# A change to a kernel

A Trainium2 kernel in Tile. Each change is traced through the code before it is run; then its result is given, and at the end why.

## The reference

~~~python
import numpy as np
def setup_inputs():
    n_experts, capacity, hidden, expert_hidden = 8, 256, 512, 2048
    return {
        "x": np.random.randn(n_experts, capacity, hidden).astype(np.float32),
        "w1": np.random.randn(n_experts, hidden, expert_hidden).astype(np.float32),
        "w2": np.random.randn(n_experts, expert_hidden, hidden).astype(np.float32),
        "b1": np.random.randn(n_experts, expert_hidden).astype(np.float32),
        "b2": np.random.randn(n_experts, hidden).astype(np.float32),
    }
def reference(x: np.ndarray, w1: np.ndarray, w2: np.ndarray,
              b1: np.ndarray, b2: np.ndarray) -> np.ndarray:
    h = np.matmul(x, w1) + b1[:, np.newaxis, :]
    h = np.maximum(h, 0)
    return (np.matmul(h, w2) + b2[:, np.newaxis, :]).astype(np.float32)
import numpy as _np_drawn
_drawn = setup_inputs
def setup_inputs():
    _np_drawn.random.seed(5911908)
    return _drawn()
~~~

## The kernel

This version passes the check below.

~~~python
from contextlib import ExitStack
import concourse.bass as bass
import concourse.tile as tile
from concourse import bass_utils, mybir
from concourse._compat import with_exitstack
@with_exitstack
def kernel_body(
    ctx: ExitStack,
    tc: tile.TileContext,
    x: bass.AP,
    w1: bass.AP,
    w2: bass.AP,
    b1: bass.AP,
    b2: bass.AP,
    out: bass.AP,
):
    nc = tc.nc
    fp32 = mybir.dt.float32
    fp16 = mybir.dt.float16
    relu = mybir.ActivationFunctionType.Relu
    PE = mybir.EngineType.PE
    E, T, H = x.shape
    M = w1.shape[2]
    P = 128
    nTB = T // P
    nKC = H // P
    nJ = M // P
    half = nJ // 2
    FIRST = 12
    B = 32
    nB = P // B
    LAG = 3
    NW = 3
    NPH = 4
    GROUPS = {0: 4, 4: 2}
    HALVED = (E - 2, E - 1)
    X_LOADS = {2: 2, 4: 4}
    group_of = {first + i: (first, n) for first, n in GROUPS.items() for i in range(n)}
    def sbuf(name, shape, dtype):
        return ctx.enter_context(nc.sbuf_tensor(name, shape, dtype))
    def sem(name):
        return ctx.enter_context(nc.semaphore(name=name))
    ones1 = sbuf("ones1", [1, P], fp16)
    warm = sbuf("warm", [1, P], fp16)
    b2_sb = sbuf("b2_sb", [1, (LAG + E) * H], fp16)
    b1_rows = sbuf("b1_rows", [E * nB, M // nB], fp32)
    b1T = sbuf("b1T", [P, nJ * B + nB - 1], fp32)
    w1_sb = sbuf("w1_sb", [P, NW * nKC * M], fp16)
    w2_sb = sbuf("w2_sb", [P, NW * nJ * H], fp16)
    xT = sbuf("xT", [P, 2 * nKC * T], fp16)
    hT = sbuf("hT", [P, (LAG + 1) * nJ * T], fp16)
    x32 = [sbuf(f"x32_{e}", [P, nTB, H], fp32) for e in range(2)]
    x16 = {}
    for e in range(2):
        x16[e] = (sbuf(f"x_{e}", [P, nTB, H], fp16), 0, nTB)
    x_group = {}
    for first, n in X_LOADS.items():
        R = n * T // P
        x_group[first] = sbuf(f"x_{first}", [P, R, H], fp16)
        for i in range(n):
            x16[first + i] = (x_group[first], i * (P // n), R)
    results = {}
    for first, n in GROUPS.items():
        t = sbuf(f"out_{first}", [P, n * nTB, H], fp32)
        for i in range(n):
            results[first + i] = t
    results[E - 2], results[E - 1] = x32
    ph = ctx.enter_context(nc.psum_tensor("ph", [P, NPH, H], fp32))
    po = ctx.enter_context(nc.psum_tensor("po", [P, 2 * nTB * H], fp32))
    landed = {}
    def load(engine, key, **kw):
        landed[key] = sem(f"d_{key}")
        engine.dma_start(**kw).then_inc(landed[key], 16)
    s_b1 = sem("b1T")
    s_xT = sem("xT")
    s_ph = sem("ph")
    s_credit = sem("ph_free")
    s_po = sem("po")
    s_out = [sem(f"out{tb}") for tb in range(nTB)]
    s_go = sem("weights")
    s_last = sem("last_stores")
    nc.vector.sem_inc(s_last, 16 * len(HALVED))
    def transposes(e):
        t, p0, R = x16[e]
        n = R // nTB
        if e >= 2:
            first = max(f for f in X_LOADS if f <= e)
            nc.vector.wait_ge(landed[f"x{first}"], 16)
            nc.vector.wait_ge(s_ph, nJ * (e - 1))
        mine = xT[:, e % 2 * nKC * T : (e % 2 + 1) * nKC * T].rearrange("p (kc t) -> p kc t", kc=nKC)
        last = None
        for g in range(T // R // B):
            src = t[p0 + B * g : p0 + B * (g + 1)]
            for b in range(nB):
                block = src[:, :, b * (H // nB) : (b + 1) * (H // nB)].rearrange(
                    "p (n tb) (i kc) -> p tb kc n i", tb=nTB, kc=nKC)
                dst = mine[b * B : (b + 1) * B].rearrange(
                    "p kc (tb g i n) -> p tb g kc n i", tb=nTB, i=B, n=n)
                if n == 1:
                    last = nc.vector.transpose(out=dst[:, :, g, :, 0, :], in_=block[:, :, :, 0, :])
                    continue
                for tb in range(nTB):
                    last = nc.vector.transpose(out=dst[:, tb, g], in_=block[:, tb])
        return last
    nc.vector.memset(ones1[:], 1.0)
    tc.keep_in_program_order(nc.scalar.activation(out=warm[:], in_=ones1[:], func=relu))
    tc.keep_in_program_order(nc.scalar.dma_start(
        out=b1_rows[:], in_=b1.rearrange("e (b i) -> (e b) i", b=nB)))
    for e in range(2):
        nc.sync.dma_start(out=x32[e][:], in_=x[e].rearrange("(p tb) h -> p tb h", tb=nTB))
    nc.vector.tensor_copy(out=x16[0][0][:], in_=x32[0][:])
    transposes(0)
    tc.keep_in_program_order(nc.scalar.copy(out=x16[1][0][:], in_=x32[1][:]))
    section = ctx.enter_context(ExitStack())
    by_hand = section.enter_context(tc.tile_critical(
        sync_engine=mybir.EngineType.SP, no_gpsimd_drain=True))
    def load_x(first):
        n = X_LOADS[first]
        R = n * T // P
        load(nc.gpsimd, f"x{first}", out=x_group[first][:],
             in_=x[first : first + n].rearrange("e (p r) h -> (e p) r h", r=R))
    def load_w1(e):
        if e >= NW:
            nc.gpsimd.wait_ge(s_ph, nJ * (e - NW + 1))
        at = e % NW * nKC * M
        load(nc.gpsimd, f"w1_{e}",
             out=w1_sb[:, at : at + nKC * M].rearrange("p (kc m) -> p kc m", kc=nKC),
             in_=w1[e].rearrange("(p kc) m -> p kc m", kc=nKC))
    def load_w2(e):
        if e >= NW:
            nc.gpsimd.wait_ge(s_po, nTB * (e - NW + 1))
        dst = w2_sb[:, e % NW * nJ * H : (e % NW + 1) * nJ * H].rearrange("p (j h) -> p j h", j=nJ)
        src = w2[e].rearrange("(p j) h -> p j h", j=nJ)
        cuts = (0, FIRST, nJ) if e in HALVED else (0, nJ)
        for lo, hi in zip(cuts, cuts[1:]):
            load(nc.gpsimd, f"w2_{e}_{lo}", out=dst[:, lo:hi], in_=src[:, lo:hi])
    def flush(first):
        n = GROUPS[first]
        for tb in range(nTB):
            nc.gpsimd.wait_ge(s_out[tb], first + n)
        load(nc.gpsimd, f"out{first}", in_=results[first][:],
             out=out[first : first + n].rearrange("e (p r) h -> (e p) r h", r=n * nTB))
    load_w1(0)
    load(nc.gpsimd, "b2", out=b2_sb[:, LAG * H :],
         in_=b2.rearrange("e h -> (e h)").rearrange("(o f) -> o f", o=1))
    for s in range(1, E + LAG - 1):
        if s < E:
            if s in X_LOADS:
                load_x(s)
            load_w1(s)
        if s >= LAG:
            load_w2(s - LAG)
    load_w2(E - 1)
    tc.wait_critical_data_deps()
    for first in GROUPS:
        flush(first)
    nc.vector.sem_inc(s_last, -16 * len(HALVED))
    nc.vector.sem_inc(s_xT, 1)
    for b in range(nB):
        turned = nc.vector.transpose(
            out=b1T[b * B : (b + 1) * B, nB - 1 - b : nB - 1 - b + nJ * B],
            in_=b1_rows[:].rearrange("r (i j) -> r j i", j=nJ),
        )
    turned.then_inc(s_b1, 1)
    def evict(e, tb):
        engine = nc.vector if tb else nc.scalar
        copy = nc.vector.tensor_copy if tb else nc.scalar.copy
        first, n = group_of.get(e, (e, 1))
        rows = P // n
        at = (e - first) * rows
        engine.wait_ge(s_po, nTB * e + tb + 1)
        for k in range(n):
            bank = (e % 2 * nTB + tb) * H
            last = copy(out=results[e][at : at + rows, k * nTB + tb, :],
                        in_=po[k * rows : (k + 1) * rows, bank : bank + H])
        last.then_inc(s_out[tb], 1)
    for s in range(E + LAG):
        if s + 1 < E:
            transposes(s + 1).then_inc(s_xT, 1)
        if s >= LAG:
            evict(s - LAG, 1)
    nc.scalar.wait_ge(s_b1, 1)
    for s in range(E + LAG):
        if s < E:
            split = group_of.get(s, (s, 1))[1]
            if s > LAG:
                nc.scalar.wait_ge(s_po, nTB * (s - LAG))
            for j in range(nJ):
                mine = hT[:, s % (LAG + 1) * nJ * T : (s % (LAG + 1) + 1) * nJ * T]
                bias_at = j * B + s * nB + nB - 1
                nc.scalar.wait_ge(s_ph, nJ * s + j + 1)
                nc.scalar.activation(
                    out=mine.rearrange("p (tb j k i) -> p j tb k i", tb=nTB, j=nJ, k=split)[:, j],
                    in_=ph[:, j % NPH, 0:T].rearrange("p (tb i k) -> p tb k i", tb=nTB, k=split),
                    func=relu,
                    bias=b1T[:, bias_at : bias_at + 1],
                    scale=1.0,
                ).then_inc(s_credit, 1)
        if s >= LAG:
            evict(s - LAG, 0)
    for first in GROUPS:
        nc.scalar.wait_ge(landed[f"out{first}"], 16)
    def go(key, n=1):
        nc.sync.wait_ge(landed[key], 16)
        nc.sync.sem_inc(s_go, n)
    def store(e, p0, p1, engine):
        dst = out[e].rearrange("(p r) h -> p r h", r=nTB)
        engine.dma_start(out=dst[p0:p1], in_=results[e][p0:p1]).then_inc(s_last, 16)
    for s in range(E + LAG):
        if s == 0:
            nc.sync.wait_ge(landed["b2"], 16)
        if s < E:
            nc.sync.wait_ge(s_xT, s + 1)
            go(f"w1_{s}")
        e = s - LAG
        if e >= 2:
            for tb in range(nTB):
                nc.sync.wait_ge(s_out[tb], e - 1)
        if e >= 0 and e not in HALVED:
            go(f"w2_{e}_0", 2 * nTB)
        elif e == E - 2:
            go(f"w2_{e}_0")
            go(f"w2_{e}_{FIRST}", 2 * nTB - 1)
        elif e == E - 1:
            go(f"w2_{e}_0")
            for tb in range(nTB):
                nc.sync.wait_ge(s_out[tb], e)
            store(E - 2, 0, P, nc.sync)
            go(f"w2_{e}_{FIRST}", 2 * nTB - 1)
    for tb in range(nTB):
        nc.sync.wait_ge(s_out[tb], E)
    store(E - 1, 0, P, nc.sync)
    nc.tensor.sem_inc(s_credit, NPH)
    def take(s, n=1):
        nc.tensor.wait_ge(s, n).then_inc(s, -n)
    def at(value, most):
        return nc.tensor.snap(value.with_bounds(min_val=0, max_val=most))
    with nc.Fori(0, E + LAG, 1, engines=[PE]) as s:
        nc.tensor.wait_ge(s_credit, NPH)
        w_at = at(s % NW * (nKC * M), (NW - 1) * nKC * M)
        with nc.tensor.If(s < E):
            x_at = at(s % 2 * (nKC * T), nKC * T)
            take(s_go)
            with nc.Fori(w_at, w_at + nJ, half, engines=[PE]) as w_from:
                w_from = w_from.with_bounds(min_val=0, max_val=(NW - 1) * nKC * M + half)
                for j in range(half):
                    for kc in range(nKC):
                        last = nc.tensor.matmul(
                            ph[:, j % NPH, 0:T],
                            w1_sb[:, bass.ds(w_from + (kc * M + j), P, nJ)],
                            xT[:, bass.ds(x_at + kc * T, T)],
                            start=(kc == 0),
                            stop=(kc == nKC - 1),
                        )
                        if kc == 0:
                            last.wait_op(s_credit, j + 1, "sem-ge")
                    last.then_inc(s_ph, 1)
                nc.tensor.sem_inc(s_credit, -half)
        with nc.tensor.If(s >= LAG):
            t_at = at((s + 1) % (LAG + 1) * (nTB * H), LAG * nTB * H)
            with nc.Fori(t_at, t_at + nTB * H, H, engines=[PE]) as t:
                t = t.with_bounds(min_val=0, max_val=((LAG + 1) * nTB - 1) * H)
                nc.tensor.wait_ge(s_go, 1)
                bank = po[:, bass.ds((t % (2 * nTB * H)).with_bounds(min_val=0, max_val=(2 * nTB - 1) * H), H)]
                nc.tensor.matmul(bank, ones1[:], b2_sb[:, bass.ds(s * H, H)],
                                 start=True, stop=False)
                for j in range(nJ):
                    if j == FIRST:
                        nc.tensor.wait_ge(s_go, 2)
                    last = nc.tensor.matmul(
                        bank,
                        hT[:, bass.ds(t * (nJ * P // H) + j * P, P)],
                        w2_sb[:, bass.ds(w_at + j * H, H)],
                        start=False,
                        stop=(j == nJ - 1),
                    )
                last.then_inc(s_po, 1)
                nc.tensor.sem_inc(s_go, -2)
    section.close()
    landing = nc.sync.nop().wait_op(s_last, 16 * len(HALVED), "sem-ge")
    tc.add_manual_dep(landing.ins, by_hand.name, mybir.DependencyInfo(
        mybir.DependencyClass.NoSync, mybir.DependencyReason.DATA), reason="behind the section")
_INS = ['x', 'w1', 'w2', 'b1', 'b2']
_OUTS = [((8, 256, 512), 'float32')]
def kernel(**inputs):
    import numpy as _np
    import concourse.bacc as _bacc
    import concourse.tile as _tile
    from concourse import mybir as _mybir
    from concourse.bass_utils import run_bass_kernel_spmd as _run
    nc = _bacc.Bacc("TRN2", target_bir_lowering=False, num_devices=1)
    arrays, args = {}, []
    for name in _INS:
        a = _np.ascontiguousarray(inputs[name])
        if a.dtype.kind in "iu":
            a = a.astype(_np.int64)
        arrays[f"in_{name}_dram"] = a
        args.append(nc.dram_tensor(f"in_{name}_dram", a.shape, _mybir.dt.from_np(a.dtype), kind="ExternalInput").ap())
    for i, (shape, dtype) in enumerate(_OUTS):
        dt = _mybir.dt.from_np(_np.dtype(dtype))
        args.append(nc.dram_tensor(f"out_{i}_dram", shape, dt, kind="ExternalOutput").ap())
    with _tile.TileContext(nc) as tc:
        kernel_body(tc, *args)
    r = _run(nc, [arrays], core_ids=[0])
    got = tuple(r.results[0][f"out_{i}_dram"] for i in range(len(_OUTS)))
    return got[0]
~~~

## The check

Each version is built for the chip and then run in the instruction-level simulator with its race detector on. The run must end, and the outputs must be finite and agree with the reference within bounds. A version can fail by a data race, a semaphore race, a deadlock, NaN or inf, wrong values, a read of memory that it has not written, or a refusal by the build. The simulator fills memory that was never written with NaN and refuses most reads of bytes that still belong to an earlier tile. Tile gives a tile its slot at its first write; tiles of one tag take their slots in the order in which the code first writes them, while other ready work may be reordered; a deadlock over slots is found when the kernel is built.

## Change 1, to the kernel above

~~~diff
--- before.py
+++ after.py
@@ -162,23 +162,21 @@
             in_=b1_rows[:].rearrange("r (i j) -> r j i", j=nJ),
         )
     turned.then_inc(s_b1, 1)
-    def evict(e, tb):
-        engine = nc.vector if tb else nc.scalar
-        copy = nc.vector.tensor_copy if tb else nc.scalar.copy
+    def evict(e, tb, engine, copy, lo=0, hi=H):
         first, n = group_of.get(e, (e, 1))
         rows = P // n
         at = (e - first) * rows
         engine.wait_ge(s_po, nTB * e + tb + 1)
         for k in range(n):
             bank = (e % 2 * nTB + tb) * H
-            last = copy(out=results[e][at : at + rows, k * nTB + tb, :],
-                        in_=po[k * rows : (k + 1) * rows, bank : bank + H])
+            last = copy(out=results[e][at : at + rows, k * nTB + tb, lo:hi],
+                        in_=po[k * rows : (k + 1) * rows, bank + lo : bank + hi])
         last.then_inc(s_out[tb], 1)
     for s in range(E + LAG):
         if s + 1 < E:
             transposes(s + 1).then_inc(s_xT, 1)
         if s >= LAG:
-            evict(s - LAG, 1)
+            evict(s - LAG, 1, nc.vector, nc.vector.tensor_copy, hi=H // 2 if s - LAG == E - 1 else H)
     nc.scalar.wait_ge(s_b1, 1)
     for s in range(E + LAG):
         if s < E:
@@ -197,7 +195,8 @@
                     scale=1.0,
                 ).then_inc(s_credit, 1)
         if s >= LAG:
-            evict(s - LAG, 0)
+            evict(s - LAG, 0, nc.scalar, nc.scalar.copy)
+    evict(E - 1, 1, nc.scalar, nc.scalar.copy, lo=H // 2)
     for first in GROUPS:
         nc.scalar.wait_ge(landed[f"out{first}"], 16)
     def go(key, n=1):
@@ -228,7 +227,7 @@
             store(E - 2, 0, P, nc.sync)
             go(f"w2_{e}_{FIRST}", 2 * nTB - 1)
     for tb in range(nTB):
-        nc.sync.wait_ge(s_out[tb], E)
+        nc.sync.wait_ge(s_out[tb], E + tb)
     store(E - 1, 0, P, nc.sync)
     nc.tensor.sem_inc(s_credit, NPH)
     def take(s, n=1):
~~~

### Trace

1. The diff, in order.
   - Hunk 1: `evict` takes `engine`, `copy`, `lo`, `hi`. It slices `results[e][..., lo:hi]` and `po[..., bank + lo : bank + hi]`.
   - Hunk 1, vector loop: `evict(s - LAG, 1, ...)` has `hi=H // 2` only when `s - LAG == E - 1`.
   - Hunk 2, scalar loop: `evict(s - LAG, 0, ...)` names its engine. After the loop comes `evict(E - 1, 1, nc.scalar, nc.scalar.copy, lo=H // 2)`.
   - Hunk 3: the last SP wait becomes `nc.sync.wait_ge(s_out[tb], E + tb)`.
   - Touched: `po`, `x32[1]` (which is `results[7]`), `s_po` (waits only) and `s_out[1]`.

2. Constants: E=8, T=256, H=512, M=2048, P=128, nTB=2, nJ=16, LAG=3. `po` is [128, 2048] fp32, 8192 bytes per partition, or four 2 KiB banks. `ph` is [128, 4, 512] fp32, the other four banks. All eight banks are taken, so each `po` slot of 512 columns is exactly one bank.

3. Parameters on the unchanged trips. At s=3 the vector call is `evict(0, 1)` with lo=0 and hi=512: first=0, n=4, rows=32, at=0, `bank` = 512, four copies, wait `s_po >= 2`. These are the old slices. At s=8, e=5: `group_of[5]` = (4, 2), rows=64, at=64, bank = 3*512 = 1536, wait `s_po >= 12`. The scalar calls keep tb=0 with the full width. Nothing differs from the old code on these trips.

4. Last trip, s=10, e=7. `group_of.get(7, (7, 1))` gives n=1, rows=128, at=0. `bank` = (1*2+1)*512 = 1536. The vector reads `po[0:128, 1536:1792]` into `results[7][0:128, 1, 0:256]`. The scalar call reads `po[0:128, 1792:2048]` into `results[7][0:128, 1, 256:512]`. Together they cover the 512 columns, without overlap in SBUF. Shapes agree at [128, 256], and fp32 PSUM reads are legal on both engines.

5. Is `results[7]` free to be written? `results[E - 2], results[E - 1] = x32`, so it is `x32[1]`, read by `nc.scalar.copy(out=x16[1][0][:], in_=x32[1][:])` before the section. Expert 1's transposes read `x16[1]`, and `s_po` = 16 lies far behind `s_xT`. The added scalar write waits for `s_po` = 16 too. The bytes are free.

6. Counts of `s_out[1]`. Vector adds 1 per expert, 8 in all; scalar adds 1, so the total is 9. The final SP wait for tb=1 is E+1 = 9, reachable only with both halves done. For tb=0 it is 8, and scalar makes 8 increments. `store(E - 1, 0, P, nc.sync)` therefore starts behind all three evictions.

7. Can the scalar increment meet another wait on `s_out[1]` early? The remaining waits are flush at 4 and 6, and SP at e-1 (up to 6) and at e=7. The scalar increment needs `s_po >= 16`. PE cannot pass `nc.tensor.wait_ge(s_go, 2)` for expert 7 until SP runs `go(f"w2_{e}_{FIRST}", 2 * nTB - 1)`, which follows `nc.sync.wait_ge(s_out[tb], e)` with e=7. So seven vector increments are already in before the scalar one. The gpsimd waits at 4 and 6 were attainable from vector increments alone. No wait can be satisfied by the wrong increment, and the semaphore suspicion does not stand.

8. Does the added scalar wait hang? It asks `s_po >= 16`. PE produces 2*8 = 16 increments, and its last tb needs neither the vector nor the scalar half of expert 7. The following `landed["out..."]` waits come from flushes at `s_out` values 4 and 6. Every wait has a producer that does not depend on it.

9. Who orders the two reads of bank 3 of `po`? Vector has `engine.wait_ge(s_po, 16)` and then a copy of columns 1536:1792. Scalar has `wait_ge(s_po, 15)` with a copy from bank 2 (columns 1024:1536), then `wait_ge(s_po, 16)` and a copy of columns 1792:2048. Both are in byte range 6144 to 8191 of `po`, one 2 KiB bank, on all four quadrants.

10. Could program flow keep them apart? Between s_po=15 and s_po=16 PE runs one bias matmul plus 16 matmuls of 512 columns. At the Trainium skill's (TensorE) warm rate of roughly 131 to 216 ns each, that is over 2 µs. The scalar copy of bank 2 takes on the order of 0.6 µs, so scalar is normally parked at the wait for 16. Vector finished `evict(6, 1)` before SP's go and is parked there too. One increment of `s_po` releases both.

11. Is a read beside a read harmful? The Trainium skill (PSUM) says two different engines on the same bank and 32-partition quadrant at once raise `PSUM_COLLISION`, explicitly including a ScalarE read with a VectorE read and including disjoint columns; colliding readers mostly get wrong data. The old code avoided it: tb=0 on scalar used even banks, tb=1 on vector used odd banks. Here nothing but the shared wait relates the two.

12. Would the section's surroundings serialize it? The code lies inside `tc.tile_critical(...)`, where synchronization is written by hand; the printed lines hold no semaphore from vector to scalar between the halves. SP's wait for 9 comes after both. The order is missing.

13. Other places. PE makes no later write into bank 3, since expert 7 tb=1 is its last group. No SBUF is added. The new scalar copy reads `po` that PE has completed, since `last.then_inc(s_po, 1)` is on the matmul itself.

14. Weighing. Counts, shapes, coverage and progress hold. The one fault is the concurrent access of bank 3 by ScalarE and VectorE, released by the same `s_po` value of 16, on practically every schedule. The remaining doubt is whether the check's detector treats two reads in one bank as a conflict; the bytes themselves are disjoint, so without such a test the values would be right. The forecast is a PSUM bank conflict.

Verdict before the run: it fails with a data race (chance of passing: 30 in 100).

### Result

The version failed with a data race.

~~~text
PsumBankConflict: PSUM bank conflict (core 0): Activation READ(po) and the earlier DVE READ(po) both use PSUM bank 7, partitions 0-31, and nothing orders them: the earlier instruction is DVE instruction #124 and engine Activation is only synchronized with DVE instructions through #123.
Prior Instruction I-246 : DVE TensorCopy wait:S[po]>=16 out=[dt.float32@x32_1_set+512:[[1024, 128], [1, 256]]] in=[dt.float32@po_set+1536:[[2048, 128], [1, 256]]]  update:S[out1]++1
Current Instruction I-539 : ACT TensorCopy wait:S[po]>=16 out=[dt.float32@x32_1_set+768:[[1024, 128], [1, 256]]] in=[dt.float32@po_set+1792:[[2048, 128], [1, 256]]]  update:S[out1]++1
~~~

## Trying a fix

Steps 9 and 11 found this. DVE I-246 reads `po` from column 1536 and Activation I-539 from 1792, both in bank 7 and both released by `S[po]>=16`. The halves need separate quadrants, so a partition split keeps both engines free to run together.

~~~diff
--- before.py
+++ after.py
@@ -163,5 +163,5 @@
         )
     turned.then_inc(s_b1, 1)
-    def evict(e, tb, engine, copy, lo=0, hi=H):
+    def evict(e, tb, engine, copy, lo=0, hi=P):
         first, n = group_of.get(e, (e, 1))
         rows = P // n
@@ -170,6 +170,6 @@
         for k in range(n):
             bank = (e % 2 * nTB + tb) * H
-            last = copy(out=results[e][at : at + rows, k * nTB + tb, lo:hi],
-                        in_=po[k * rows : (k + 1) * rows, bank + lo : bank + hi])
+            last = copy(out=results[e][at + lo : at + min(hi, rows), k * nTB + tb, :],
+                        in_=po[k * rows + lo : k * rows + min(hi, rows), bank : bank + H])
         last.then_inc(s_out[tb], 1)
     for s in range(E + LAG):
@@ -177,5 +177,5 @@
             transposes(s + 1).then_inc(s_xT, 1)
         if s >= LAG:
-            evict(s - LAG, 1, nc.vector, nc.vector.tensor_copy, hi=H // 2 if s - LAG == E - 1 else H)
+            evict(s - LAG, 1, nc.vector, nc.vector.tensor_copy, hi=P // 2 if s - LAG == E - 1 else P)
     nc.scalar.wait_ge(s_b1, 1)
     for s in range(E + LAG):
@@ -197,5 +197,5 @@
         if s >= LAG:
             evict(s - LAG, 0, nc.scalar, nc.scalar.copy)
-    evict(E - 1, 1, nc.scalar, nc.scalar.copy, lo=H // 2)
+    evict(E - 1, 1, nc.scalar, nc.scalar.copy, lo=P // 2)
     for first in GROUPS:
         nc.scalar.wait_ge(landed[f"out{first}"], 16)
~~~

Vector reads partitions 0 to 63 and scalar 64 to 127, so no quadrant of bank 7 is shared, and together they cover all 512 columns. Grouped experts keep their old slices, because `min(hi, rows)` gives 32 or 64. The count of 9 on `s_out[1]` stands, and no memory is added. The remaining risk is a check that ignores quadrants; the range 0-31 in the message speaks against that. Chance of passing: 93 in 100.

The patched version passed the check.

The run confirms that splitting by partition satisfies the bank check, with 9 still reached on `s_out[1]`; the patched version was not run on a chip. The patch cures the fault and adds no order. It gives up the column split: each engine now copies 512 columns on 64 partitions. "The halves need separate quadrants" is too strong, since separate banks or a semaphore between the copies would also serve.

## Why change 1 failed

The rule goes by bank and 32-partition quadrant, not by byte, and it covers two reads. The Trainium skill's PSUM page states it, and the check enforces it. Before the change scalar took tb=0 and vector tb=1, so each bank of `po` had one reading engine. On a chip, overlapping reads would be harmed: the page measured a ScalarE read against a VectorE read raising `PSUM_COLLISION` and mostly returning wrong data.

The trace in hindsight. Steps 9 and 11 decided it, and they hold: one bank, two engines, one release value, and a rule that covers reads on disjoint columns. The counts in step 6 hold too. Step 10's timing is an estimate, but the missing order does not rest on it. The first result settles the doubt in step 14: the detector does report two reads of one bank whose bytes are disjoint. The patched version shows that it lets two engines read one bank in different quadrants.

To carry over. When a PSUM evacuation is split between ScalarE and VectorE, check that the parts lie in different banks or in different 32-partition quadrants, or that a semaphore orders the two copies. Disjoint bytes and read-only access do not make a shared bank and quadrant safe.
